# A change to a kernel

A Trainium2 kernel in Tile. Each change is traced through the code before it is run; then its result is given, and at the end why.

## The inputs

From the reference program:

~~~python
D_MODEL = 1024
BATCH = 1
SEQ = 128
DEPTH = 2
DEC_BATCH = 1
DEC_SEQ = 512
PAST_LEN = 128
GRID_W = 64
HEAD_DIM = 64
A_HEADS = 8
A_KV = 2
WINDOW = 128
B_HEADS = 4
B_DIM = 128
C_HEADS = 4
C_DK = 128
C_DV = 128
D_HEADS = 8
D_KV = 2
D_FF = 2816
Q_BLOCK = 128
MLSTM_CHUNK = 64
HGRN_CHUNK = 32
ROPE_THETA = 10000.0
N_EVEN = (DEPTH + 1) // 2
N_ODD = DEPTH // 2
ALPHA = (2 * DEPTH) ** 0.25
BETA = (8 * DEPTH) ** -0.25
EVEN_SIZES = (A_HEADS * HEAD_DIM, A_KV * HEAD_DIM, A_KV * HEAD_DIM,
              B_HEADS * B_DIM, B_HEADS * B_DIM, B_HEADS * B_DIM, 4 * B_HEADS, B_HEADS * B_DIM)
ODD_SIZES = (C_HEADS * C_DK, C_HEADS * C_DK, C_HEADS * C_DK, C_HEADS * C_DV, C_HEADS * C_DV,
             D_HEADS * HEAD_DIM, D_KV * HEAD_DIM, D_KV * HEAD_DIM)
EVEN_OUT = A_HEADS * HEAD_DIM + B_HEADS * B_DIM
ODD_OUT = C_HEADS * C_DV + D_HEADS * HEAD_DIM
NEG_INF = -1e30
F32 = jnp.float32
kernel_name = 'hybrid_diffusion_prefix_step'
~~~

The reference program's inputs, by name, type and shape:

~~~text
x_prompt: float32 [1, 128, 1024]
x_sample: float32 [1, 512, 1024]
c: float32 [1, 1024]
cache_a_k: float32 [1, 1, 128, 2, 64]
cache_a_v: float32 [1, 1, 128, 2, 64]
state_b_C: float32 [1, 1, 2, 4, 128, 128]
state_b_n: float32 [1, 1, 2, 4, 128]
state_b_m: float32 [1, 1, 2, 4]
state_c_S: float32 [1, 1, 2, 4, 128, 128]
cache_d_k: float32 [1, 1, 128, 2, 64]
cache_d_v: float32 [1, 1, 128, 2, 64]
c_ctx: float32 [1024]
ada_w: float32 [2, 1024, 9216]
ada_b: float32 [2, 9216]
ln_g: float32 [2, 3, 1024]
ln_b: float32 [2, 3, 1024]
ffn_w1: float32 [2, 2, 1024, 2816]
ffn_w3: float32 [2, 2, 1024, 2816]
ffn_w2: float32 [2, 2, 2816, 1024]
w_in_even: float32 [1, 1024, 2832]
w_out_even: float32 [1, 1024, 1024]
a_sink: float32 [1, 2, 4]
b_gate_bias: float32 [1, 4, 4]
b_norm_g: float32 [1, 4, 128]
w_in_odd: float32 [1, 1024, 3328]
w_out_odd: float32 [1, 1024, 1024]
c_lb_logits: float32 [2, 512]
c_norm_g: float32 [1, 4, 128]
d_q_norm: float32 [1, 64]
d_k_norm: float32 [1, 64]
~~~

## The kernel

This version passes the check below. Parts that the changes do not touch are left out, as marked.

~~~python
from contextlib import ExitStack
from itertools import islice
import numpy as np
import concourse.bass as bass
import concourse.tile as tile
from concourse import mybir
F32 = mybir.dt.float32
F32R = mybir.dt.float32r
I32 = mybir.dt.int32
U8 = mybir.dt.uint8
AF = mybir.ActivationFunctionType
ALU = mybir.AluOpType
AX = mybir.AxisListType
PSUM = bass.MemoryType.PSUM
P = 128
D = 1024
KD = 8
NS = 512
NT = 640
# ... lines 20 to 27 left out
NEG = -1e30
# ... lines 29 to 31 left out
class Arena:
    def __init__(self, t):
        self.t, self.pos = t, 0
    def take(self, n):
        self.pos += n
        return self.t[:, self.pos - n:self.pos]
class Net:
# ... lines 39 to 48 left out
        self.fp = pool("fp", 12)
# ... lines 50 to 57 left out
    XN, HN = KD * NT + 16, 2 * KD * NT
# ... lines 59 to 68 left out
    VN, YN, FN = 2048, 1284, 384
    def vt(self, shape, dtype=F32, name="v"):
        return self.cut(self.vp.tile([P, self.VN], dtype, tag="v", name=name), shape)
    def yt(self, shape, dtype=F32, name="y"):
        return self.cut(self.yp.tile([P, self.YN], dtype, tag="y", name=name), shape)
# ... lines 74 to 76 left out
    def ft(self, n=384, name="f"):
        return self.fp.tile([P, self.FN], F32, tag="f", name=name)[:, :n]
    def sm(self, n, tag):
        return self.small.tile([P, n], F32, tag=tag, name=tag)
# ... lines 81 to 86 left out
    def bank(self, tag, name="ps"):
        return self.psum.tile([P, 512], F32, tag=tag, name=name)
    def pm(self, name="pm"):
        return self.bank("m", name)
    def act(self, out, in_, func=AF.Copy, **k):
        return self.nc.scalar.activation(out=out, in_=in_, func=func, **k)
    def tt(self, out, in0, in1, op):
        return self.nc.vector.tensor_tensor(out=out, in0=in0, in1=in1, op=op)
    def ts(self, out, in0, s1, op0, s2=None, op1=None):
        k = {} if op1 is None else {"op1": op1}
        return self.nc.vector.tensor_scalar(out=out, in0=in0, scalar1=s1, scalar2=s2, op0=op0, **k)
    def stt(self, out, in0, s, in1, op0, op1):
        return self.nc.vector.scalar_tensor_tensor(out=out, in0=in0, scalar=s, in1=in1, op0=op0, op1=op1)
    def mm(self, out, lhsT, rhs, start=True, stop=True):
        return self.nc.tensor.matmul(out=out, lhsT=lhsT, rhs=rhs, start=start, stop=stop)
    def tr(self, out, in_):
        self.nc.tensor.transpose(out, in_, self.ident[:in_.shape[0], :in_.shape[0]])
    def split(self, hi, lo, x):
        self.act(hi, x)
        self.tt(lo, x, hi.bitcast(F32), ALU.subtract)
# ... lines 107 to 112 left out
    def unit(self, srcs, shape, pool=None):
        nc = self.nc
        raw = self.rawp.tile([P, 1024], F32, tag="raw", name="raw")
        letters = "abc"[:len(shape)]
        pat = f"p ({' '.join(letters)}) -> p {' '.join(letters)}"
        view = lambda t: t.rearrange(pat, **dict(zip(letters, shape)))
        for sel, src in srcs:
            nc.sync.dma_start(out=view(raw)[sel], in_=src)
        w = (self.vp.tile([P, 2, 1024], F32R, tag="v", name="wv") if pool == "v" else
             self.wp.tile([P, 2, 1024], F32R, tag="w", name="w"))
        self.split(w[:, 0], w[:, 1], raw)
        return view(w[:, 0]), view(w[:, 1])
    def col_unit(self, src, c0, pool=None):
        al = slice(None)
        return self.unit([(al, src[:, c0:c0 + P].rearrange("(k p) c -> p k c", p=P))], (KD, P), pool)
    def row_unit(self, src, pool=None):
        return self.unit([(slice(None), src)], (D,), pool)
    def pair_units(self, src, c0, c1):
        al = slice(None)
        return [self.unit([((al, al, j), src[q * 512:(q + 1) * 512, c:c + P].rearrange("(k p) c -> p k c", p=P))
                           for j, c in enumerate((c0, c1))], (4, 2, P)) for q in range(2)]
    def fill(self, n):
        self.due += n
        while self.due >= 1:
            self.due -= 1
            if self.filler is not None and next(self.filler, None) is None:
                self.filler = None
    def step(self, n=1):
        for _ in range(n):
            if self.pend is not None and next(self.pend, None) is None:
                self.pend = None
    def setup(self):
        nc, i = self.nc, self.i
        c = self.const
        self.ident = c.tile([P, P], F32, name="ident")
        nc.sync.dma_start(out=self.ident, in_=i["c_ident"])
        self.ones = c.tile([P, 1], F32, name="ones")
# ... lines 150 to 163 stand in the diff
                ("c", i["c"].rearrange("o (k p) -> (o k) p", p=P)),
                ("ada_b0", i["ada_b"][0].rearrange("(k p) -> k p", p=P)),
                None,
                ("ada_b1", i["ada_b"][1].rearrange("(k p) -> k p", p=P)),
                None,
                ("ln_g", i["ln_g"].rearrange("l s (k p) -> (l s k) p", p=P)),
# ... lines 170 to 177 left out
        pos = 0
        for row in rows:
            if row is None:
                pos = -(-pos // P) * P
                continue
            name, ap = row
            self.voff[name] = pos
            blk, off = divmod(pos, P)
            n = ap.shape[0]
            nc.scalar.dma_start(out=self.stage[off:off + n, blk * P:(blk + 1) * P], in_=ap)
            pos += n
# ... lines 189 to 191 left out
    def vectors(self, b):
        ps = self.pm()
        c = slice(b * P, (b + 1) * P)
        self.tr(ps[:, :P], self.stage[:, c])
# ... lines 196 to 199 left out
    def load_x(self, hf):
        nc = self.nc
        for t in CHUNKS[hf]:
            src = self.i["x_sample"][0, t * P:(t + 1) * P] if t < 4 else self.i["x_prompt"][0]
# ... lines 204 to 212 left out
    def start(self, out):
# ... lines 214 to 234 left out
        late = None
        for m in range(KD):
            raw = self.vt((2, KD, P), F32, "rawa")
            acc = [self.ft(2 * P, "acc") for _ in range(3)]
            for part in range(2):
                c0 = part * D + m * P
# ... lines 241 to 253 left out
            late = m, raw, acc
# ... lines 255 to 271 left out
    def ada(self, out, l, s, parts):
# ... lines 273 to 275 left out
        for part in parts:
            for h in range(2):
                c0 = (3 * s + part) * D + h * 512
# ... lines 279 to 287 left out
                tr = self.rawp.tile([P, 1024], F32, tag="raw", name="acct")
# ... lines 289 to 292 left out
        ps = self.pm()[:, :np_ * 16]
# ... lines 294 to 296 left out
        pv = ps.rearrange("p (a h c m) -> p a h c m", a=np_, h=2, c=2)
# ... lines 298 to 321 left out
    def norm(self, hf, sums, gb, agb, spill, out=False):
# ... lines 323 to 327 left out
        pv = self.pm("pst")
# ... lines 329 to 341 left out
        nm = self.sm(4, "nmr")
        self.stt(nm[:, :nch], mean, -1.0, rs[:, :nch], ALU.mult, ALU.mult)
        pr, pn = self.pm("prs"), self.pm("pnm")
# ... lines 345 to 411 left out
    def ffn(self, l, j, mod, tail):
        row = lambda f: self.row_unit(self.i["ffn_w2"][l, j, f * P:(f + 1) * P], "v")
# ... lines 414 to 420 left out
        for n in PIECES[:-1]:
            acts, ws = [], []
            fs = list(range(f0, f0 + n))
            while fs:
                grp = fs[:2] if self.pend is not None else fs[:1]
# ... lines 426 to 429 left out
                gs = [self.pair("g") for _ in grp]
                for hf in range(2):
                    self.ffn_a(us, gs, hf)
                    if hf == 0:
                        self.step(20)
                        load(grp[-1] + 1)
                        for f in grp:
                            ws.append(row(f))
                acts += gs
            while self.gate:
# ... lines 440 to 443 left out
        fs = list(range(f0, NF))
# ... lines 445 to 447 left out
        acts = [self.pair("g") for f in fs]
        ws = [row(f) for f in fs]
        self.fill(1000)
        self.ffn_a(us, acts, 0)
        tail(0, self.out_half(ws, acts, 0, mod, True))
        self.ffn_a(us[::-1], acts[::-1], 1)
# ... lines 454 to 465 stand in the diff
            for n, ((wh, wl), evac) in enumerate(lst):
                p = self.bank(("a1", "b")[n % 2], "pj")
                self.mm3(p[:, :b - a], [(wh[:, k], wl[:, k], self.hh[:, k, a:b], self.hl[:, k, a:b]) for k in range(KD)])
                for rest in late:
                    rest()
                late = [r for r in [evac(hf, p[:, :b - a])] if callable(r)]
# ... lines 472 to 474 left out
        for rest in late:
            rest()
    def proj_pair(self, w, c0, c1, evac):
        us = self.pair_units(w, c0, c1)
        for t in range(5):
            p = self.bank("a1", "pn")
            o = p[:, :256]
            c = slice(t * P, (t + 1) * P)
            for k in range(KD):
                wh, wl = (u[:, k % 4].rearrange("p a b -> p (a b)") for u in us[k // 4])
                self.mm(o, self.hh[:, k, c], wh, k == 0, False)
# ... lines 486 to 491 stand in the diff
        self.nc.vector.stream_shuffle(out=t2, in_=src, mask=[(j + 16) % 32 for j in range(32)])
        self.tt(t1, src, cs[:, 0, o0:o0 + n], ALU.mult)
        self.nc.gpsimd.tensor_tensor(out=t2, in0=t2, in1=cs[:, 1, o0:o0 + n], op=ALU.mult)
        self.nc.gpsimd.tensor_tensor(out=out, in0=t1, in1=t2, op=ALU.add)
    def att_keys(self, kk, kT, g):
        p0, o0 = 64 * g, 64 * (1 - g)
        kh, kl = kk[:, 0], kk[:, 1]
        for n in range(2):
            c = slice(384 * n, 384 * n + 384)
            src = kT[n][p0:p0 + 64]
            self.act(kh[p0:p0 + 64, c], src)
            self.act(kh[o0:o0 + 64, c], src)
            self.tt(kl[p0:p0 + 64, c], src, kh[p0:p0 + 64, c].bitcast(F32), ALU.subtract)
            self.tt(kl[o0:o0 + 64, c], src, kh[p0:p0 + 64, c].bitcast(F32), ALU.subtract)
    def att_values(self, kT, c_k, c_v, vT, ov):
        nc = self.nc
        ctx = self.ft(256, "ctx")
        nc.sync.dma_start(out=ctx[:, 0:P], in_=c_k.rearrange("t g d -> t (g d)"))
        nc.sync.dma_start(out=ctx[:, P:2 * P], in_=c_v.rearrange("t g d -> t (g d)"))
# ... lines 511 to 524 stand in the diff
            for n, t in enumerate(ch):
                self.tr(ps[:, n * P:(n + 1) * P], vT[hf][:, n * P:(n + 1) * P])
            vs = self.ft(len(ch) * P, "vs")
            self.act(vs, ps[:, :len(ch) * P])
            for n, t in enumerate(ch):
                put(t if t < 4 else 5, vs[:, n * P:(n + 1) * P])
                if t == 4:
                    nc.sync.dma_start(out=ov.rearrange("t g d -> t (g d)"), in_=vs[:, n * P:(n + 1) * P])
        return vv
    def out_rows(self, src, dst):
        ps = self.pm()
        self.tr(ps[:, :P], src)
        st = self.ft(P, "st")
        self.act(st, ps[:, :P])
        self.nc.sync.dma_start(out=dst, in_=st)
    def q_stack(self, st, q):
        for hd in range(2):
            p0, o0 = 64 * hd, 64 * (1 - hd)
            for (a, b), qh in zip(HALVES, q):
                src = qh[p0:p0 + 64]
# ... lines 545 to 664 stand in the diff
        a, b = HALVES[hf]
        k = len(ch)
        ss = self.sm(4, "ss")
        for n, c in enumerate(ch):
            self.act(self.ft(P, "junk"), hs[c], AF.Square, accum_out=ss[:, n:n + 1])
        self.ts(ss[:, :k], ss[:, :k], 1.0 / 128.0, ALU.mult, 1e-6, ALU.add)
        rs = self.sm(4, "hrs")
        nc.gpsimd.tensor_tensor(out=rs[:, :k], in0=ss[:, :k], in1=self.mhalf[:, :k], op=ALU.pow)
        ps = self.pm("ho")
        for n, c in enumerate(ch):
            yn = self.ft(P, "yn")
            self.stt(yn, hs[c], rs[:, n:n + 1], gate[:, c], ALU.mult, ALU.mult)
            self.tr(ps[:, n * P:(n + 1) * P], yn)
        y = self.ft(b - a, "yh")
        self.act(y, ps[:, :b - a], scale=g)
        self.split(yt[0][:, a:b], yt[1][:, a:b], y)
    def out_group(self, wo, grp, acts, mod, tail=None):
        ws = [self.row_unit(wo[(4 * grp + f) * P:(4 * grp + f + 1) * P]) for f in range(4)]
        for hf in range(2):
            s = self.out_half(ws, acts, hf, mod, tail is not None, "a1")
            if tail is not None:
                self.step(10)
                tail(hf, s)
    def pairs(self, src, vs):
        out = []
        for n, v in enumerate(vs):
            out.append(self.pair("yp", v))
            self.split(*out[-1], src[:, n])
        return out
    @staticmethod
    def weave(*gens):
        gens = list(gens)
        while gens:
            for e in list(gens):
                for _ in range(e[1]):
                    if next(e[0], e) is e:
                        gens.remove(e)
                        break
    def even(self, mod, tail):
# ... lines 704 to 706 left out
        t = [self.vt((2048,), F32, "rows") for _ in range(2)]
        t = [u[:, n * NT:(n + 1) * NT] for u in t for n in range(3)]
        t.append(self.rawp.tile([P, 1024], F32, tag="raw", name="rows")[:, :NT])
        rows = self.mlstm_rows(mc, t, w)
        gates = next(rows)
        E = Arena(self.wp.tile([P, self.VN], F32, tag="w", name="E"))
        er = [E.take(512) for _ in range(2)]
        self.cossin = E.take(1024).rearrange("p (a b) -> p a b", a=2)
        nc.sync.dma_start(out=self.cossin, in_=i["c_rope"])
        kT = [self.ft(384, "kT") for _ in range(2)]
        vT = [self.ft(b - a, "vT") for a, b in HALVES]
# ... lines 718 to 728 left out
        room = head_room(0, self.yt((5 * (P + 1),), F32, "va"))
        cols = self.mlstm_cols(room, 0)
        ahead = cols[:2]
        self.proj_group([gates, (self.col_unit(w, 512, "v"), ev_rope(kT)),
                         (self.col_unit(w, 640, "v"), lambda hf, p: self.act(vT[hf], p))] +
                        [(self.col_unit(w, c0), ev) for c0, ev in ahead])
# ... lines 735 to 753 stand in the diff
            for n, q in enumerate(qs):
                self.proj(w, (2 * g + n) * P, ev_rope(q), "v" if g == 0 else None)
            return qs
# ... lines 757 to 765 stand in the diff
            vas = self.vt((2048,), F32, "va")
            for h in range(1, 4):
# ... lines 768 to 774 stand in the diff
            return [(self.mlstm_head(n, heads[n], [ar.take(NT) for _ in range(3)] + [ar.take(NS)], yb, n % 2 == 1, *st), 1)
                    for n in (h, h + 1)]
        ya = self.pairs(yds[0], (False, False)) + self.pairs(yds[1][:, 0:1], (False,))
        ar = Arena(self.xpool.tile([P, self.XN], F32, tag="x", name="xarena"))
        self.weave(*both(ar, 0), (proj, 1))
        ya += self.pairs(yds[1][:, 1:2], (True,))
        self.new_x(True)
        ar = Arena(self.hpool.tile([P, self.HN], F32, tag="h", name="harena"))
        self.weave(*both(ar, 2))
        self.out_group(wo, 0, ya, mod)
        self.new_h()
        self.out_group(wo, 1, yb, mod, tail)
    def mlstm_rows(self, mc, t, w):
        nc, i = self.nc, self.i
        raw = mc.take(P).rearrange("p (k c) -> p k c", k=KD)
# ... lines 790 to 793 left out
        gbias = mc.take(1)
        nc.gpsimd.memset(gbias, 0.0)
        m0 = mc.take(1)[0:64]
        nc.gpsimd.memset(m0, 0.0)
        for q, src in enumerate((0, 2, 1, 3)):
            r = raw[:, :, 4 * src:4 * src + 4]
            self.split(wgv[:, 0, :, 32 * q:32 * q + 4], wgv[:, 1, :, 32 * q:32 * q + 4], r)
            nc.sync.dma_start(out=gbias[32 * q:32 * q + 4], in_=i["b_gate_bias"][0, src].rearrange("(h o) -> h o", o=1))
# ... lines 802 to 805 left out
        ma = mc.take(NT)
        mu = ma[0:64]
        def evac(hf, p):
            a, b = HALVES[hf]
            self.act(gi[:, a:b], p[0:64], AF.Identity, bias=gbias[0:64])
            self.act(z[:, a:b], p[64:128], AF.Identity, bias=gbias[64:128])
        yield (wgv[:, 0], wgv[:, 1]), evac
        self.act(e, z, AF.Abs)
        self.act(e, e, AF.Exp, scale=-1.0)
        self.ts(u, e, 1.0, ALU.add)
        self.ts(d, u, -1.0, ALU.add, 1e-30, ALU.max)
        nc.vector.reciprocal(out=d, in_=d)
# ... lines 818 to 838 left out
        scan(out=mu[B, NS - 1::-1], data0=D0[B, NS - 1::-1], data1=rt[B, NS - 1::-1], initial=m0[B],
             op0=ALU.add, op1=ALU.max)
        mp = mc.take(5)[0:64]
        nc.gpsimd.memset(mp, 0.0)
        mn = mc.take(5)[0:64]
        nc.gpsimd.memset(mn, 0.0)
        self.tt(mn[F], bc[F, P - 1::P], mu[F, P - 1::P], ALU.add)
        self.tt(mn[B], bc[B, ::P], mu[B, ::P], ALU.add)
# ... lines 847 to 851 left out
        self.tt(c5(e), mp[:, :, None].to_broadcast([64, 5, P]), c5(mu), ALU.subtract)
        self.act(ma[64:128], e, AF.Exp)
        self.tt(gi, bc, mu, ALU.add)
        self.act(rt[64:128], gi, AF.Exp, scale=-1.0)
# ... lines 856 to 858 left out
        col = mc.take(80).rearrange("p (c q) -> p c q", c=5)
        for hf, ch in enumerate(CHUNKS):
            ps = self.pm()
            for n, c in enumerate(ch):
                self.tr(ps[:, n * P:(n + 1) * P], rt[:, c * P:(c + 1) * P])
            pv = ps[:, :len(ch) * P].rearrange("p (c q r) -> p c q r", q=4, r=32)
            for n, c in enumerate(ch):
                self.act(col[:, c].rearrange("p (q r) -> p q r", q=4), pv[:, n, :, 0:4])
        tri = mc.take(2 * P).rearrange("p (a b) -> p a b", a=2)
        nc.sync.dma_start(out=tri, in_=i["c_tri"])
        nident = mc.take(64)[0:64]
        self.ts(nident, self.ident[0:64, 0:64], -1.0, ALU.mult)
        self.mrows = ma, col, tri, nident
    def mlstm_cols(self, ar, h):
        sl = lambda t, hf: t[:, HALVES[hf][0]:HALVES[hf][1]]
        return [(768 + h * P, lambda hf, p: self.act(sl(ar[0], hf), p)),
                (1280 + h * P, lambda hf, p: self.act(sl(ar[1], hf), p, scale=BSCALE))]
    def mlstm_in(self, ar, cols, w, h, heads):
        nc = self.nc
# ... lines 878 to 892 stand in the diff
        c5 = lambda t: t.rearrange("p (c t) -> p c t", c=5)
        kn, hs, W = c5(temps[0]), c5(kT), temps[1:3]
        qps = (temps[3], qT)
        for hf, ch in enumerate(CHUNKS):
            ps = self.pm()
            for n, c in enumerate(ch):
                self.tr(ps[:, n * P:(n + 1) * P], kT[:, c * P:(c + 1) * P])
            self.act(kn[:, ch[0]:ch[-1] + 1], ps[:, :len(ch) * P].rearrange("p (c t) -> p c t", t=P))
        ws = self.sm(10, "ws").rearrange("p (a b) -> p a b", a=2)
        for hf, ch in enumerate(CHUNKS):
            a, b = HALVES[hf]
            kq = self.bank("a2", "kq")
            for n, c in enumerate(ch):
                cc = slice(c * P, (c + 1) * P)
                self.mm(kq[:, n * P:(n + 1) * P], kT[:, cc], qT[:, cc])
            for dr in range(2):
                r = 32 * dr + h
                nmu = self.bank("b", "nmu")
                self.mm(nmu[:, :b - a], nident[:, r:r + 1].to_broadcast([64, P]), ma[0:64, a:b])
                for n, c in enumerate(ch):
                    self.stt(W[dr][:, c * P:(c + 1) * P], nmu[:, n * P:(n + 1) * P], col[:, c, 4 * dr + h:4 * dr + h + 1],
                             tri[:, dr], ALU.add, ALU.min)
                self.act(W[dr][:, a:b], W[dr][:, a:b], AF.Exp)
                last = P - 1 if dr == 0 else 0
                nc.vector.tensor_copy(out=ws[:, dr, ch[0]:ch[-1] + 1],
                                      in_=W[dr][:, a:b].rearrange("p (c t) -> p c t", t=P)[:, :, last])
                self.tt(W[dr][:, a:b], W[dr][:, a:b], kq[:, :b - a], ALU.mult)
            yield
        dec = self.sm(8, "dec").rearrange("p (a b) -> p a b", a=2)
        for dr in range(2):
            r = 32 * dr + h
            last = P - 1 if dr == 0 else 0
            for hf in range(2):
                a, b = (0, 384) if hf == 0 else (384, 512)
                ab = self.pm("ab")
                self.mm(ab[:, :b - a], self.ident[64:128, 64 + r:64 + r + 1].to_broadcast([64, P]), ma[64:128, a:b])
                self.tt(qps[dr][:, a:b], qT[:, a:b], ab[:, :b - a], ALU.mult)
                nc.vector.tensor_copy(out=dec[:, dr, a // P:b // P],
                                      in_=ab[:, :b - a].rearrange("p (c t) -> p c t", t=P)[:, :, last])
        two = lambda name: self.ft(2 * P + 4, name).rearrange("p (a b) -> p a b", a=2)
# ... lines 933 to 937 left out
        for n in range(5):
            cs = (n, 3 - n) if n < 4 else (4, 4)
            num = self.bank("b", "num")[:, :2 * P + 2].rearrange("p (a b) -> p a b", a=2)
            for dr, c in enumerate(cs):
                cc = slice(c * P, (c + 1) * P)
# ... lines 943 to 946 left out
            den = self.sm(4, "bden")
            self.act(den[:, 0:2], num[:, :, P], AF.Abs)
            self.tt(den[:, 0:2], den[:, 0:2], em[:, e0:e1 + (1 if e1 > e0 else -1):e1 - e0], ALU.max)
            nc.vector.reciprocal(out=den[:, 2:4], in_=den[:, 0:2])
            for dr, c in enumerate(cs):
                if n < 2 or n == 4 and dr == 0:
                    self.act(hs[:, c], num[:, dr, 0:P], scale=den[:, 2 + dr:3 + dr])
                else:
                    self.stt(hs[:, c], num[:, dr, 0:P], den[:, 2 + dr:3 + dr], hs[:, c], ALU.mult, ALU.add)
            if n != 3:
                kw = two("kw")
                dC = self.pm("dC")[:, :2 * P + 2].rearrange("p (a b) -> p a b", a=2)
# ... lines 959 to 961 left out
                C2 = two("C2")
                if n < 4:
                    for dr, c in enumerate(cs):
                        self.stt(C2[:, dr, 0:P + 1], C[:, dr, 0:P + 1], dec[:, dr, c:c + 1], dC[:, dr], ALU.mult, ALU.add)
# ... lines 966 to 972 left out
            yield
        yb.append(self.pair("yb", in_v))
        yt = yb[-1]
        for hf in range(2):
            self.head_out([hs[:, c] for c in range(5)], so, self.v("b_norm_g", h, 1), yt, hf)
    def odd(self, mod, tail):
        nc, i = self.nc, self.i
# ... lines 980 to 986 stand in the diff
        hsel, bsel, gq, room5 = Z.take(2), Z.take(P)[0:2], Z.take(2), Z.take(NT)
        nc.sync.dma_start(out=hsel, in_=i["c_hsel"])
        nc.sync.dma_start(out=bsel, in_=i["c_bsel"])
        for j in range(2):
            nc.sync.dma_start(out=gq[64 * j:64 * j + 64, 0:1], in_=i["d_q_norm"].rearrange("o p -> p o"))
            nc.sync.dma_start(out=gq[64 * j:64 * j + 64, 1:2], in_=i["d_k_norm"].rearrange("o p -> p o"))
        kT = [self.ft(384, "kT") for _ in range(2)]
        vT = [self.ft(b - a, "vT") for a, b in HALVES]
        def normed(c0, dst, which, pool=None):
            segs = (((0, 384, 0),), ((0, P, 0), (P, 2 * P, dst[1].shape[-1] - P)))
            def ev(hf, p):
# ... lines 998 to 1002 left out
                sq = self.ft(b - a, "qsq")
                self.act(sq, p, AF.Square)
                pv = self.bank("a2", "qss")
                for n in range(len(ch)):
                    self.mm(pv[:, 2 * n:2 * n + 2], sq[:, n * P:(n + 1) * P], hsel)
                rs, rp = self.sm(6, "qrs"), self.sm(6, "qrp")
                self.ts(rs[:, :nch], pv[:, 0:nch], 1e-6, ALU.add)
                nc.gpsimd.tensor_tensor(out=rp[:, :nch], in0=rs[:, :nch], in1=self.mhalf[:, 0:nch], op=ALU.pow)
                def rest():
                    pt = self.bank("a2", "qrt")
                    for n in range(len(ch)):
                        self.tr(pt[0:2, n * P:(n + 1) * P], rp[:, 2 * n:2 * n + 2])
                    rr = self.ft(b - a, "rr")
                    self.act(rr[0:2], pt[0:2, :b - a])
                    pb = self.bank("a2", "qrb")
                    self.mm(pb[:, :b - a], bsel, rr[0:2])
                    for s, e, o in segs[hf]:
                        d = dst[hf][:, o:o + e - s]
                        self.stt(d, d, gq[:, which:which + 1], pb[:, s:e], ALU.mult, ALU.mult)
# ... lines 1022 to 1024 left out
            return self.col_unit(w, c0, pool), ev
        q0 = [self.ft(e - a, "q") for a, e in HALVES]
        room = [t[:, n] for t in (self.yt((2, NT), F32, "hi") for _ in range(2)) for n in range(2)] + [room5]
        cols = self.hgrn_cols(room, 0, lb)
        ahead = cols[:1]
        self.proj_group([normed(3072, kT, 1, "v"), (self.col_unit(w, 3200, "v"), lambda hf, p: self.act(vT[hf], p)),
                         normed(2560, q0, 0, "v")] + [(self.col_unit(w, c0), ev) for c0, ev in ahead])
        self.out_rows(kT[1][:, 256:384], self.o["new_cache_d_k"][0, 0].rearrange("t g d -> t (g d)"))
        vv = self.att_values(kT, i["cache_d_k"][0, 0], i["cache_d_v"][0, 0], vT, self.o["new_cache_d_v"][0, 0])
        yds = [self.yt((2, NT), F32, "yd") for _ in range(2)]
        def queries(g):
            qs = [q0] if g == 0 else []
# ... lines 1037 to 1043 stand in the diff
                while len(room) < 5:
                    t = self.vt((2048,), F32, "hi")
                    room += [t[:, n * NT:(n + 1) * NT] for n in range(3)]
# ... lines 1047 to 1053 stand in the diff
        nc.gpsimd.tensor_copy(out=lmask, in_=wide)
        yc = []
        def both(room, h):
            return [(self.hgrn_head(n, heads[n], room[n - h], yc, lmask, n == 3), 1) for n in (h, h + 1)]
        yd = self.pairs(yds[0], (False, False)) + self.pairs(yds[1][:, 0:1], (False,))
        ar = Arena(self.xpool.tile([P, self.XN], F32, tag="x", name="xarena"))
        wr = [Arena(self.wp.tile([P, self.VN], F32, tag="w", name="hw")) for _ in range(2)]
        self.weave(*both(([ar.take(2 * NT) for _ in range(2)] + [ar.take(NT) for _ in range(2)],
                          [a.take(2 * NT) for a in wr] + [a.take(NT) for a in wr]), 0), (proj, 1))
        yd += self.pairs(yds[1][:, 1:2], (True,))
        self.new_x(True)
        ar = Arena(self.hpool.tile([P, self.HN], F32, tag="h", name="harena"))
        self.weave(*both([[ar.take(2 * NT) for _ in range(2)] + [ar.take(NT) for _ in range(2)] for _ in range(2)], 2))
        self.out_group(wo, 1, yd, mod)
        self.new_h()
        self.out_group(wo, 0, yc, mod, tail)
    def lower_bound(self):
        nc = self.nc
        e = self.sm(8, "lbe").rearrange("p (l h) -> p l h", l=2)
        lg = self.v("c_lb", 0, 8).rearrange("p (l h) -> p l h", l=2)
        m = self.sm(4, "lbm")
        self.tt(m, lg[:, 0], lg[:, 1], ALU.max)
        self.tt(e, lg, m[:, None, :].to_broadcast([P, 2, 4]), ALU.subtract)
        self.act(e, e, AF.Exp)
        lb = self.sm(8, "lb").rearrange("p (l h) -> p l h", l=2)
        self.tt(m, e[:, 0], e[:, 1], ALU.add)
        nc.vector.reciprocal(out=m, in_=m)
        self.tt(lb[:, 0], e[:, 1], m, ALU.mult)
        self.ts(lb[:, 1], lb[:, 0], -1.0, ALU.mult, 1.0, ALU.add)
        return lb
    def hgrn_cols(self, room, h, lb):
        qT, f0, f1 = room[0:3]
# ... lines 1086 to 1089 left out
        def evf(f):
            def ev(hf, p):
                a, b = HALVES[hf]
                self.act(f[:, a:b], p, AF.Sigmoid)
                self.ts(f[:, a:b], f[:, a:b], lb[:, 1, h:h + 1], ALU.mult, lb[:, 0, h:h + 1], ALU.add)
            return ev
        return [(h * P, evq), (512 + h * P, evf(f1)), (1024 + h * P, evf(f0))]
    def hgrn_in(self, room, cols, w, h, heads):
# ... lines 1098 to 1112 stand in the diff
        Q, K = (t.rearrange("p (d t) -> p d t", d=2) for t in temps[0:2])
        S, kcs = qT, temps[2:4]
        for pl in (1, 0):
            nc.gpsimd.tensor_scalar(out=K[:, pl], in0=ft[pl], scalar1=-1.0, scalar2=1.0, op0=ALU.mult, op1=ALU.add)
            self.tt(Q[:, pl], qT, ft[pl], ALU.mult)
        kc = kcs[1]
        self.tt(kc, K[:, 0], K[:, 1], ALU.add)
        D = self.ft(160, "diag").rearrange("p (c t) -> p c t", c=5)
        blocks = [(c, r, slice(c * P + 32 * r, c * P + 32 * r + 32)) for c in range(5) for r in range(4)]
        ps = self.bank("a2", "lv")[:, :160].rearrange("p (c t) -> p c t", c=5)
# ... lines 1123 to 1125 left out
        tb = list(ft)
        for lev in range(7):
            hh = 1 << lev
            nb = NT // (2 * hh)
            halves = lambda t: t.rearrange("p (n two h) -> p n two h", two=2, h=hh)
            if lev < 5:
# ... lines 1132 to 1135 left out
                ps = self.bank("a2", "lv")[:, :160].rearrange("p (c t) -> p c t", c=5)
                for c, r, cc in blocks:
                    rhs = bass.AP(tensor=qb.tensor, offset=qb.offset + cc.start,
                                  ap=[qb.ap[0], [2 * hh, 32 // (2 * hh)], [NT + hh, 2], [1, hh]])
                    self.mm(ps[32 * r:32 * r + 32, c], kc[:, cc], rhs)
                nc.vector.copy_predicated(out=D, mask=lmask[:, lev, None, :].to_broadcast([P, 5, 32]), data=ps)
            else:
                if lev == 5:
                    full = [self.bank(t, "full")[:, :b - a].rearrange("p (c t) -> p c t", t=P) for t, (a, b) in zip(("a2", "b"), HALVES)]
                    for hf, ch in enumerate(CHUNKS):
                        for r in range(4):
                            c = slice(32 * r, 32 * r + 32)
                            self.mm(full[hf][c, :, c], self.ident[:, c], D[:, ch[0]:ch[-1] + 1])
                for hf, ch in enumerate(CHUNKS):
                    for n, c in enumerate(ch):
                        for o in range(0, P, 2 * hh):
                            fst, snd = slice(o, o + hh), slice(o + hh, o + 2 * hh)
                            at = lambda t: slice(c * P + t.start, c * P + t.stop)
# ... lines 1154 to 1179 left out
        st = [[None] * 4 for _ in range(2)]
        for d in range(2):
            dr = 1 - d
            room = [self.ft(384, "state") for _ in range(2)]
            room = [room[0][:, n * P:(n + 1) * P] for n in range(3)] + [room[1][:, n * P:(n + 1) * P] for n in range(2)]
            s0 = room[0]
# ... lines 1186 to 1191 left out
            for n, c in enumerate(order[:3]):
                self.stt(room[n + 1], s0, tb[d][:, c:c + 1], ps[:, n], ALU.mult, ALU.add)
                s0 = st[d][order[n + 1]] = room[n + 1]
# ... lines 1195 to 1211 left out
        yt = yc[-1]
        for hf in range(2):
            self.head_out(o, gt, self.v("c_norm_g", h, 1), yt, hf)
    def run(self, upto=6):
# ... lines 1216 to 1231 left out
        for n, (l, s) in enumerate(subs):
            last = n == len(subs) - 1
# ... lines 1234 to 1237 left out
            def tail(hf, sums):
# ... lines 1239 to 1254 left out
def consts():
# ... lines 1256 to 1261 left out
    pos = np.where((p % 64 < 32)[:, None], (t // 64)[None], (t % 64)[None]).astype(f)
# ... lines 1263 to 1265 left out
    band = np.stack([np.where(b >= a, 0.0, NEG), np.where(b <= a, 0.0, NEG)], 1).astype(f)
# ... lines 1267 to 1291 left out
    for name, shape in _OUTS:
# ... lines 1293 to 1298 left out
~~~

## The check

Each version is built for the chip and then run in the instruction-level simulator with its race detector on. The run must end, and the outputs must be finite and agree with the reference within bounds. A version can fail by a data race, a semaphore race, a deadlock, NaN or inf, wrong values, a read of memory that it has not written, or a refusal by the build. The simulator fills memory that was never written with NaN and refuses most reads of bytes that still belong to an earlier tile. Tile gives a tile its slot at its first write; tiles of one tag take their slots in the order in which the code first writes them, while other ready work may be reordered; a deadlock over slots is found when the kernel is built. The race detector takes semaphore waits and drains, with what follows from them, as order. Queue order serves between TensorE's matmuls and transposes, except in the row-tile case below; on another engine it does not order a compute instruction's write after an earlier compute instruction's read, whatever the distance. It also counts as data races, when nothing orders them, two engines on one PSUM bank and 32-partition quadrant, reads included; two matmuls from different row tiles of one tiling mode into one bank and quadrant; and two Pool instructions in which different Q7 cores both read or both write the same 16 partitions, the cores being counted from each operand's start partition. A wait on an engine's compute instruction covers its earlier compute instructions. Most reads of SBUF or PSUM bytes last written under another tensor's name are refused, padding included.

## Change 1, to the kernel above

~~~diff
--- before.py
+++ after.py
@@ -150,14 +150,8 @@
         nc.vector.memset(self.ones, 1.0)
         self.fold = c.tile([P, 32], F32, name="fold")
         nc.vector.tensor_reduce(out=self.fold, in_=self.ident.rearrange("p (a b) -> p b a", b=32), axis=AX.X, op=ALU.add)
-        self.minus = c.tile([P, 32], F32, name="minus")
-        nc.vector.memset(self.minus, -1.0)
         self.mean_w = c.tile([P, 1], F32, name="mean_w")
         nc.vector.memset(self.mean_w, 1.0 / D)
-        self.sel = c.tile([64, P], F32R, name="sel")
-        nc.gpsimd.memset(self.sel.bitcast(F32), 0.0)
-        for r in (0, 32):
-            nc.gpsimd.memset(self.sel[r:r + 1].bitcast(F32), 1.0)
         self.mhalf = c.tile([P, 64], F32, name="mhalf")
         nc.vector.memset(self.mhalf, -0.5)
         rows = [("c_ctx", i["c_ctx"].rearrange("(k p) -> k p", p=P)),
@@ -454,12 +448,16 @@
         s = self.out_half(ws, acts, 1, mod, True)
         self.step(10)
         tail(1, s)
-    def proj(self, w, c0, evac, pool=None):
+    def proj(self, *a):
+        for _ in self.proj_steps(*a):
+            pass
+    def proj_steps(self, w, c0, evac, pool=None):
         wh, wl = self.col_unit(w, c0, pool)
         for hf, (a, b) in enumerate(HALVES):
             p = self.bank("a1", "pj")
             self.mm3(p[:, :b - a], [(wh[:, k], wl[:, k], self.hh[:, k, a:b], self.hl[:, k, a:b]) for k in range(KD)])
             evac(hf, p[:, :b - a])
+            yield
     def proj_group(self, lst):
         late = []
         for hf, (a, b) in enumerate(HALVES):
@@ -486,6 +484,7 @@
                 self.mm(o, self.hl[:, k, c], wh, False, False)
                 self.mm(o, self.hh[:, k, c], wl, False, k == KD - 1)
             evac(t, o.rearrange("p (a b) -> p a b", a=2))
+            yield
     def rope(self, out, src, o0, n):
         cs = self.cossin
         t1, t2 = self.ft(n, "t1"), self.ft(n, "t2")
@@ -511,14 +510,9 @@
         ps = self.pm()
         self.tr(ps[:, :P], ctx[:, 0:P])
         self.act(kT[1][:, P:2 * P], ps[:, :P])
-        vv = [self.yt((6, 192), F32R, "vals") for _ in range(2)]
-        for n in range(2):
-            nc.gpsimd.memset(vv[n][:, :, 64:128].bitcast(F32), 1.0 - n)
-        outer = lambda n, d: bass.AP(tensor=vv[n].tensor, offset=vv[n][:, d, 0:1].offset,
-                                     ap=[vv[n].ap[0], [128, 2], [1, 64]])
+        vv = [self.yt((6, P), F32R, "vals") for _ in range(2)]
         def put(d, src):
-            src = src.rearrange("p (a b) -> p a b", a=2)
-            self.split(outer(0, d), outer(1, d), src)
+            self.split(vv[0][:, d], vv[1][:, d], src)
         put(4, ctx[:, P:2 * P])
         for hf, ch in enumerate(CHUNKS):
             ps = self.pm()
@@ -545,120 +539,116 @@
                 self.act(st[p0:p0 + 64, hd, a:b], src, scale=QSCALE)
                 self.stt(st[o0:o0 + 64, hd, a:b], src, QSCALE, st[p0:p0 + 64, hd, a:b].bitcast(F32),
                          ALU.mult, ALU.subtract)
-    def att_max(self, q, ks, pieces, mask, sink, R):
+    def att_probs(self, q, ks, tiles, masks, nsink, room, out):
         nc = self.nc
-        kh, kl = ks
-        nk = sum(e - s for s, e in pieces)
-        mx = self.sm(8, "mx")
-        if nk > 512:
-            tail = self.bank("a2", "s2")
-            s = pieces[-1][1] - P
+        mx, nm, su = self.sm(8, "mx"), self.sm(4, "nm"), self.sm(12, "su")
+        def scores(o, hd, t0, t1):
+            for n, k in enumerate(ks):
+                self.mm(o, q[:, hd], k[:, t0 * P:t1 * P], n == 0, n == 1)
+        def minus(c):
+            if nsink is None:
+                self.ts(nm[:, c], mx[:, c], -1.0, ALU.mult)
+            else:
+                self.stt(nm[:, c], mx[:, c], -1.0, nsink[:, c], ALU.mult, ALU.min)
+        two = []
+        if len(tiles) == 1:
+            p = self.bank("a2", "s1")
             for hd in range(4):
-                o = tail[:, hd * P:(hd + 1) * P]
-                self.mm(o, q[:, hd], kh[:, s:s + P], True, False)
-                self.mm(o, q[:, hd], kl[:, s:s + P], False, True)
-            nc.vector.tensor_reduce(out=mx[:, 4:8], in_=tail.rearrange("p (a b) -> p a b", a=4), op=ALU.max, axis=AX.X)
-        w = min(nk, 512)
+                scores(p[:, hd * P:(hd + 1) * P], hd, tiles[0], tiles[0] + 1)
+            nc.vector.tensor_reduce(out=mx[:, 0:4], in_=p.rearrange("p (a b) -> p a b", a=4), op=ALU.max, axis=AX.X)
+            minus(slice(0, 4))
+            for hd in range(4):
+                r = room[hd][0][:, 0:P]
+                self.act(r, p[:, hd * P:(hd + 1) * P], AF.Exp, bias=nm[:, hd:hd + 1], accum_out=su[:, hd:hd + 1])
+                out.append([r])
+            yield
+        else:
+            for hd in range(4):
+                pos, parts, at = 0, [], []
+                for r in room[hd]:
+                    ts = tiles[pos:pos + r.shape[-1] // P]
+                    pos += len(ts)
+                    if not ts:
+                        break
+                    n = len(parts)
+                    p = self.bank(("a2", "b")[n if len(room[hd]) > 1 else hd % 2], "s1")
+                    o = 0
+                    while o < len(ts):
+                        e = o + 1
+                        while e < len(ts) and ts[e] == ts[e - 1] + 1:
+                            e += 1
+                        scores(p[:, o * P:e * P], hd, ts[o], ts[e - 1] + 1)
+                        o = e
+                    p = p[:, :len(ts) * P]
+                    if masks and n == 0:
+                        v = p.rearrange("p (a b) -> p a b", b=P)[:, masks[0]]
+                        self.tt(v, v, masks[1], ALU.add)
+                    nc.vector.tensor_reduce(out=mx[:, 4 * n + hd:4 * n + hd + 1], in_=p, op=ALU.max, axis=AX.X)
+                    parts.append((p, r[:, :len(ts) * P]))
+                    at += [r[:, i * P:(i + 1) * P] for i in range(len(ts))]
+                c = slice(hd, hd + 1)
+                if len(parts) > 1:
+                    self.tt(mx[:, c], mx[:, c], mx[:, 4 + hd:5 + hd], ALU.max)
+                minus(c)
+                for n, (p, r) in enumerate(parts):
+                    self.act(r, p, AF.Exp, bias=nm[:, c], accum_out=su[:, 4 * n + hd:4 * n + hd + 1])
+                if len(parts) > 1:
+                    two.append(hd)
+                out.append(at)
+                if hd % 2 == 1:
+                    yield
+        if two:
+            a, b = two[0], two[-1] + 1
+            self.tt(su[:, a:b], su[:, a:b], su[:, 4 + a:4 + b], ALU.add)
+        if nsink is not None:
+            self.tt(su[:, 8:12], nm, nsink, ALU.subtract)
+            self.act(su[:, 8:12], su[:, 8:12], AF.Exp)
+            self.tt(su[:, 0:4], su[:, 0:4], su[:, 8:12], ALU.add)
+        nc.vector.reciprocal(out=su[:, 4:8], in_=su[:, 0:4])
         for hd in range(4):
-            p = self.bank("a2", "s1")
-            pos = 0
-            for s, e in pieces:
-                e = min(e, s + w - pos)
-                o = p[:, pos:pos + e - s]
-                self.mm(o, q[:, hd], kh[:, s:e], True, False)
-                self.mm(o, q[:, hd], kl[:, s:e], False, True)
-                pos += e - s
-            if mask is not None:
-                self.tt(p[:, :mask.shape[-1]], p[:, :mask.shape[-1]], mask, ALU.add)
-            nc.vector.tensor_reduce(out=mx[:, hd:hd + 1], in_=p[:, :w], op=ALU.max, axis=AX.X)
-        if nk > 512:
-            self.tt(mx[:, 0:4], mx[:, 0:4], mx[:, 4:8], ALU.max)
-        if sink is not None:
-            self.tt(mx[:, 0:4], mx[:, 0:4], sink, ALU.max)
-        row = self.bank("a2", "row")
-        for n in range(2):
-            dg = self.ft(2 * P, "dg")
-            nc.gpsimd.tensor_tensor(out=dg.rearrange("p (a b) -> p a b", a=2),
-                                    in0=self.ident[:, None, :].to_broadcast([P, 2, P]),
-                                    in1=mx[:, 2 * n:2 * n + 2, None].to_broadcast([P, 2, P]), op=ALU.mult)
-            self.mm(row[0:32, 2 * P * n:2 * P * (n + 1)], self.minus, dg)
-        self.act(R[0:32], row[0:32])
-        self.tt(R[32:64], row[0:32], R[0:32].bitcast(F32), ALU.subtract)
-        if sink is None:
-            return None
-        es = []
-        for n in range(2):
-            e = self.ft(2 * P, "es")
-            for hd in range(2):
-                self.act(e[0:32, hd * P:(hd + 1) * P], row[0:32, (2 * n + hd) * P:(2 * n + hd + 1) * P], AF.Exp,
-                         bias=sink[0:32, 2 * n + hd:2 * n + hd + 1])
-            es.append(self.fp.tile([P, self.FN], F32R, tag="f", name="esr")[:, :2 * P])
-            self.act(es[n][0:32], e[0:32])
-            self.tt(es[n][32:64], e[0:32], es[n][0:32].bitcast(F32), ALU.subtract)
-        return es
-    def att_out(self, g, j, q, ks, vv, tiles, bands, R, es, er, pr, yd):
-        kh, kl = ks
-        pv = self.pm("pv")
-        vc = slice(64 * g, 64 * g + P)
+            n = len(tiles)
+            for r in room[hd]:
+                w = min(n, r.shape[-1] // P)
+                n -= w
+                if w:
+                    self.ts(r[:, :w * P], r[:, :w * P], su[:, 4 + hd:5 + hd], ALU.mult)
+    def att_out(self, g, j, tiles, probs, vv, pr, yd):
+        pv = self.pm("pv")[0:64]
+        vc = slice(64 * g, 64 * g + 64)
         last = len(tiles) - 1
         for n, t in enumerate(tiles):
-            ps = self.bank("b", "sT")
-            o = ps.rearrange("p (a b) -> p a b", a=4)
-            c = slice(t * P, (t + 1) * P)
-            self.mm(o, kh[:, c], q, True, False)
-            self.mm(o, kl[:, c], q, False, False)
-            if bands[n] is not None:
-                self.mm(o, self.ident_r, bands[n][:, None, :].to_broadcast([P, 4, P]), False, False)
-            self.mm(ps, self.sel, R[0:64], False, True)
-            e, (hi, lo) = er[n % 2], pr[n % 2]
-            self.act(e, ps, AF.Exp)
-            self.split(hi, lo, e)
+            ps = self.bank("b", "pT")
+            for hd in range(4):
+                self.tr(ps[:, hd * P:(hd + 1) * P], probs[hd][n])
+            hi, lo = pr[n % 2]
+            self.split(hi, lo, ps)
             self.mm(pv, vv[0][:, t, vc], hi, n == 0, False)
             self.mm(pv, vv[0][:, t, vc], lo, False, False)
-            self.mm(pv, vv[1][:, t, vc], hi, False, n == last and es is None)
-        if es is not None:
-            for n in range(2):
-                self.mm(pv[:, 2 * P * n:2 * P * (n + 1)], self.sel_mid[:, vc], es[n][0:64], False, n == 1)
-        y0, s0 = 64 * g, 64 * (1 - g)
-        for n in range(2):
-            rc = self.ft(2 * P, "rc")
-            self.nc.vector.reciprocal(out=rc[y0:y0 + 64], in_=pv[s0:s0 + 64, 2 * P * n:2 * P * (n + 1)])
-            for hd in range(2):
-                c = slice((2 * n + hd) * P, (2 * n + hd + 1) * P)
-                self.tt(yd[64 * hd:64 * hd + 64, n, j * P:(j + 1) * P], pv[y0:y0 + 64, c],
-                        rc[y0:y0 + 64, hd * P:(hd + 1) * P], ALU.mult)
-    def attention(self, kT, vv, queries, spec, yds, er, sink=None):
+            self.mm(pv, vv[1][:, t, vc], hi, False, n == last)
+        pv = pv.rearrange("p (n hd t) -> p hd n t", n=2, hd=2)
+        for hd in range(2):
+            self.act(yd[64 * hd:64 * hd + 64, :, j * P:(j + 1) * P], pv[:, hd])
+    def attention(self, kT, vv, queries, spec, yds, room, nsink=None):
         ar = Arena(self.xpool.tile([P, self.XN], F32R, tag="x", name="att"))
         st = ar.take(4 * NT).rearrange("p (a b) -> p a b", a=4)
         kk = ar.take(2 * 768).rearrange("p (a b) -> p a b", a=2)
-        Rs = [ar.take(512) for _ in range(2)]
         pr = self.wp.tile([P, 2, 2, 512], F32R, tag="w", name="pr")
         pr = [(pr[:, n, 0], pr[:, n, 1]) for n in range(2)]
         ks = kk[:, 0], kk[:, 1]
-        late = None
         qs = queries(0)
         for n in range(10):
             g, j = divmod(n, 5)
             if j == 0:
-                if late is not None:
-                    late()
-                    late = None
                 self.att_keys(kk, kT, g)
                 for b in range(2):
                     self.q_stack(st[:, 2 * b:2 * b + 2], qs[b])
-            pieces, mask, bands = spec[j]
-            q = st[:, :, j * P:(j + 1) * P]
-            tiles = [t for s, e in pieces for t in range(s // P, e // P)]
-            sk = None if sink is None else sink[:, 4 * g:4 * g + 4]
-            es = self.att_max(q, ks, pieces, mask, sk, Rs[n % 2])
-            if late is not None:
-                late()
-            late = (lambda *a: lambda: self.att_out(*a))(
-                g, j, q, ks, vv, tiles, bands or [None] * len(tiles), Rs[n % 2], es, er, pr, yds[g])
+            tiles, masks = spec[j]
+            probs = []
+            yield from self.att_probs(st[:, :, j * P:(j + 1) * P], ks, tiles, masks,
+                                      None if nsink is None else nsink[:, 4 * g:4 * g + 4], room, probs)
             if n == 4:
                 qs = queries(1)
-            yield
-        late()
+            self.att_out(g, j, tiles, probs, vv, pr, yds[g])
     def head_out(self, hs, gate, g, yt, hf):
         nc = self.nc
         ch = CHUNKS[hf]
@@ -735,19 +725,11 @@
         self.out_rows(kT[1][:, 256:384], self.o["new_cache_a_k"][0, 0].rearrange("t g d -> t (g d)"))
         vv = self.att_values(kT, i["cache_a_k"][0, 0], i["cache_a_v"][0, 0], vT, self.o["new_cache_a_v"][0, 0])
         bm = self.modp.tile([P, 1024], F32, tag="acc", name="bm", bufs=1)
-        nc.gpsimd.memset(bm[:, P:2 * P], 0.0)
-        nc.sync.dma_start(out=bm[:, 0:P], in_=i["c_band"][:, 0])
-        nc.sync.dma_start(out=bm[:, 2 * P:3 * P], in_=i["c_band"][:, 1])
-        sink = bm[:, 3 * P:3 * P + 8]
-        nc.sync.dma_start(out=sink, in_=i["a_sink"].rearrange("o g h -> o (g h)").to_broadcast([P, 8]))
-        fr = [self.fp.tile([P, self.FN], F32R, tag="f", name="fr") for _ in range(2)]
-        right, left, self.ident_r = fr[0][:, 0:P], fr[0][:, P:2 * P], fr[0][:, 2 * P:3 * P]
-        self.act(right, bm[:, 0:P])
-        self.act(left, bm[:, 2 * P:3 * P])
-        self.act(self.ident_r, self.ident)
-        self.sel_mid = fr[1][0:64, 0:192]
-        nc.gpsimd.memset(self.sel_mid.bitcast(F32), 0.0)
-        nc.gpsimd.tensor_copy(out=self.sel_mid[:, 64:128], in_=self.sel[:, 0:64])
+        nc.sync.dma_start(out=bm[:, 0:2 * P], in_=i["c_band"].rearrange("p a b -> p (a b)"))
+        band = bm[:, 0:2 * P].rearrange("p (a b) -> p a b", a=2)
+        nsink = bm[:, 2 * P:2 * P + 8]
+        nc.sync.dma_start(out=nsink, in_=i["a_sink"].rearrange("o g h -> o (g h)").to_broadcast([P, 8]))
+        self.ts(nsink, nsink, -1.0, ALU.mult)
         yds = [self.yt((2, NT), F32, "yd") for _ in range(2)]
         def queries(g):
             qs = [[self.ft(e - a, "q") for a, e in HALVES] for _ in range(2)]
@@ -757,9 +739,10 @@
         spec = []
         for j in range(4):
             lo, hi = max(0, j - 1), min(4, j + 2)
-            bands = [left if t < j else right if t > j else None for t in range(lo, hi)] + [None]
-            spec.append(([(lo * P, hi * P), (512, 640)], bm[:, (lo - j + 1) * P:(hi - j + 1) * P], bands))
-        spec.append(([(640, 768)], None, None))
+            masks = ((slice(1, 2), band[:, 1:2]) if j == 0 else (slice(0, 1), band[:, 0:1]) if j == 3 else
+                     (slice(0, 3, 2), band))
+            spec.append((list(range(lo, hi)) + [4], masks))
+        spec.append(([5], None))
         heads = []
         def projections(room, cols):
             yield from self.mlstm_in(room, cols, w, 0, heads)
@@ -768,7 +751,9 @@
                 room = head_room(h, vas)
                 yield from self.mlstm_in(room, self.mlstm_cols(room, h), w, h, heads)
         proj = projections(room, cols[len(ahead):])
-        self.weave((self.attention(kT, vv, queries, spec, yds, er, sink), 1), (rows, 1), (islice(proj, 9 - len(ahead)), 1))
+        room = [[er[0]], [er[1]], [bm[:, 384:896]], [self.ft(384, "pq"), bm[:, 896:1024]]]
+        self.weave((self.attention(kT, vv, queries, spec, yds, room, nsink), 1), (rows, 1),
+                   (islice(proj, 5 + 2 * 9), 1))
         st = self.mrows
         yb = []
         def both(ar, h):
@@ -878,15 +863,13 @@
         qT, kT = ar[0:2]
         so, va = (t.rearrange("p (c t) -> p c t", c=5) for t in ar[2:4])
         for col in cols:
-            self.proj(w, *col)
-            yield
+            yield from self.proj_steps(w, *col)
         def ev(t, p):
             self.act(va[:, t, 0:P], p[:, 0])
             self.act(so[:, t], p[:, 1], AF.Sigmoid)
-        self.proj_pair(w, 1792 + h * P, 2320 + h * P, ev)
         nc.gpsimd.memset(va[:, :, P:P + 1], 1.0)
         heads.append((qT, kT, va, so))
-        yield
+        yield from self.proj_pair(w, 1792 + h * P, 2320 + h * P, ev)
     def mlstm_head(self, h, ins, temps, yb, in_v, ma, col, tri, nident):
         nc, i = self.nc, self.i
         qT, kT, va, so = ins
@@ -980,7 +963,7 @@
         w, wo = i["w_in_odd"][0], i["w_out_odd"][0]
         lb = self.lower_bound()
         E = Arena(self.wp.tile([P, self.VN], F32, tag="w", name="E"))
-        er = [E.take(512) for _ in range(2)]
+        er = [E.take(256) for _ in range(4)]
         self.cossin = E.take(1024).rearrange("p (a b) -> p a b", a=2)
         nc.sync.dma_start(out=self.cossin, in_=i["c_rope"])
         Z = Arena(self.modp.tile([P, 1024], F32, tag="acc", name="oc", bufs=1))
@@ -1037,7 +1020,7 @@
             new = [[self.ft(e - a, "q") for a, e in HALVES] for _ in range(len(qs), 2)]
             self.proj_group([normed(2560 + (2 - len(new) + 2 * g + n) * P, q, 0, None if g else "v") for n, q in enumerate(new)])
             return qs + new
-        spec = [([(0, 640)], None, None)] * 4 + [([(640, 768)], None, None)]
+        spec = [([0, 1, 2, 3, 4], None)] * 4 + [([5], None)]
         heads = []
         def projections(room, cols):
             for h in range(4):
@@ -1047,7 +1030,8 @@
                 yield from self.hgrn_in(room[:5], cols or self.hgrn_cols(room, h, lb), w, h, heads)
                 room, cols = room[5:], None
         proj = projections(room, cols[len(ahead):])
-        self.weave((self.attention(kT, vv, queries, spec, yds, er), 1), (islice(proj, 12 - len(ahead)), 1))
+        room = [[self.ft(384, "pq"), r] for r in er]
+        self.weave((self.attention(kT, vv, queries, spec, yds, room), 1), (islice(proj, 2 * 2 + 5 + 2 * 11), 1))
         lmask = self.fp.tile([P, 4 * self.FN], U8, tag="f", name="lmask")[:, :160].rearrange("p (a b) -> p a b", a=5)
         wide = self.rawp.tile([P, 1024], I32, tag="raw", name="wide")[:, :160].rearrange("p (a b) -> p a b", a=5)
         nc.sync.dma_start(out=wide, in_=i["c_lmask"])
@@ -1098,15 +1082,13 @@
         qT, f0, f1 = room[0:3]
         v, gt = (r.rearrange("p (c t) -> p c t", c=5) for r in room[3:5])
         for n, col in enumerate(cols):
-            self.proj(w, *col, "v" if h == 0 and n < 2 else None)
-            yield
+            yield from self.proj_steps(w, *col, "v" if h == 0 and n < 2 else None)
         def evv(t, p):
             self.act(v[:, t], p[:, 0])
             self.act(gt[:, t], p[:, 1], AF.Sigmoid)
             self.tt(gt[:, t], gt[:, t], p[:, 1], ALU.mult)
-        self.proj_pair(w, 1536 + h * P, 2048 + h * P, evv)
         heads.append((qT, (f0, f1), v, gt))
-        yield
+        yield from self.proj_pair(w, 1536 + h * P, 2048 + h * P, evv)
     def hgrn_head(self, h, ins, temps, yc, lmask, in_v):
         nc, i = self.nc, self.i
         qT, ft, v, gt = ins
~~~

### Trace

**Step 1, the hunks.**
- Setup: drops `minus` and `sel`.
- `proj` drains a new generator, `proj_steps`, that yields per half; `proj_pair` yields per tile. Both hold tag "w" (or "v") units across a yield, with bank "a1".
- `att_values`: `vv` shrinks to `(6, P)` in tag "y"; the ones columns go.
- `att_max` becomes `att_probs` (banks "a2" and "b"; small tags "mx", "nm", "su"; probabilities in `room`).
- `att_out`: transposes into "b", output in `pv[0:64]` on "m".
- `attention`: `late` and `Rs` go, and `att_probs` yields inside.
- `even`: `bm` layout, `nsink`, `masks`, `room`, islice 23. `odd`: `er` 4×256, four "pq" tiles in tag "f", islice 31.
- `mlstm_in`, `hgrn_in`: `heads.append` comes before the pair.

**Step 2, removed names.** Printed users of `self.sel`, `self.minus`, `ident_r` and `sel_mid` all lie in removed lines. Most of `norm` is left out, so a use there cannot be read.

**Step 3, space inside the arenas.** `E`: 2·512+1024 = 2048 in even, 4·256+1024 = 2048 in odd, and VN is 2048. The x arena takes 4·640+1536 = 4096 of 5136. `vals` needs 768 of 1284. `bm` has band 0:256, `nsink` 256:264, room 384:896 and 896:1024. Nothing overlaps.

**Step 4, even masks.** For j=0, tiles are [0,1,4] and `band[:, 1:2]` goes on index 1, tile j+1. The old mask put zeros on tile 0 and c_band[:,1] on tile 1, which agrees. For j=1, tiles [0,1,2,4] get bands 0 and 1 on indices 0 and 2. For j=3, tiles [2,3,4] get band 0 on index 0. The slice `0:3:2` needs three tiles in part 0: a 512 room holds four and `pq` holds three, so it stays in range. Both sides are [P,2,P], with only `v` in PSUM among the inputs.

**Step 5, `att_probs` by hand.** Even, j=1, hd=0: one room, four tiles. `scores` runs columns 0:384 and then tile 4 at 384:512 of one bank. Each region finishes its start and stop pair before the next region's start, so clearing the bank's written-bits harms no open sum. For hd=3, parts are three tiles on "a2" and one on "b"; `mx[:,7]` is merged into `mx[:,3]`, and `two=[3]` adds su[7] to su[3]. At j=0 hd=3 has three tiles, `if not ts: break` fires, and `two` is empty. In odd every head has 3+2 tiles and su 4:8 is fully written before the add. At j=4 one bank has four 128-column regions, and su 0:4 is all written. Is su 4:8 read unwritten? In even only column 7 is read, after `accum_out` wrote it; `reciprocal` then writes 4:8.

**Step 6, sink.** `nsink` is −sink; `min(-mx, -sink)` is −max. `nm - nsink` is sink−max, whose exponential is added to the sum. The algebra holds. The scaling loop covers n tiles: 4 as 3+1, 5 as 3+2.

**Step 7, `att_out`.** `probs[hd][n]` is F32 [P,128]; four transposes with the F32 `ident` fill 512 columns of "b". `split` reads that bank on ScalarE, then on VectorE; the subtract needs `hi`, so the two engines' reads are ordered. The product has lhsT [128,64], moving [128,512] and output on partitions 0:64, with `start` at n=0 and stop on the last product. Column order (2n+hd)·P matches the old code, and `p (n hd t) -> p hd n t` gives [64,2,128] on both sides of the copy. Contraction is 128 rows everywhere, so no row tiles differ.

**Step 8, values.** `put` writes tiles 4, 0..3 and 5, all six, into hi and lo under their own tiles. `spec` asks only for 0..5. Keys 0:768 come from `kT[0]` 384 and `kT[1]` 384, with context at tile 4.

**Step 9, can units held across a yield deadlock tag "w"?** The danger is `queries(1)`, which needs new "w" slots while `E` and `pr` are live. Attention yields 2·4+1 = 9 times before it, so it runs in attention's tenth call, after nine projection steps. Even: head 0 has no columns left, so its pair is 5 steps; head 1's two columns give 4. Nine ends exactly after the second column's last half, and head 1's pair is not begun. Odd: `cols[1:]` gives 2·2 = 4, plus pair 5, again nine, ending after the pair. No unit is part-used at that point. The pool's depth is left out, but the simultaneous set there stays as it was. Elsewhere `E`, `pr` and two pair units were already live together.

**Step 10, islice totals.** Even: 5+9+9 = 23. Odd: 9+11+11 = 31. Both end after head 2's pair, as 7 and 11 did before. Head 3 stays for the second weave, whose calls read `heads[0]` and `heads[1]`. Appending early publishes handles only; heads 2 and 3 are read after that weave has drained.

**Step 11, tag "f", 12 slots.** Odd is worse: `kT` 2, four `pq`, four new `q` tiles make 10 during `queries(1)`. The old `q` tiles end with `q_stack` at n=0 and `vT` ended in `att_values`. Temporaries are `sq`, then `rr`, then perhaps `t1` and `t2`. `sq` is freed by the `pv` matmuls, and `rr` by the `pb` matmul. Two slots serve them in turn. Lines 998 to 1002 and 1022 to 1024 are left out; a third simultaneous temporary there would be the risk, and none is printed. Even holds one `pq` where `fr` held two.

**Step 12, second weaves.** Projections now take 9 or 11 steps beside the heads, so a head's `yb` or `yc` pair may be written before head 3's last buffers. Those pairs outlive the weave either way, and the `temps` that `both` hands to the heads lie in arenas. In odd, `wr` 2 plus pair 2 gives four "w" tiles, as before. No cycle appears in the printed lines.

**Step 13, name capture.** `room` is reassigned after `projections(room, ...)` bound its argument, and `both` takes its own parameter. Nothing printed captures the new list.

**Step 14, weighing.** No fault was followed to failure. The riskiest new access is the four long-lived `pq` tiles beside `queries(1)` in odd; the count 2+4+4 with two-slot temporaries closes it as far as printed. The held "w" units close by the nine-step alignment. The forecast is that the version passes, with slot deadlock the main remaining doubt.

Verdict before the run: it passes the check (chance of passing: 79 in 100).

### Result

The version passed the check. It also gave the right result on a Trainium2 chip.

## Why change 1 passed

A near version read memory that it had not written, or went out of bounds:

~~~text
RuntimeError: Attempt to read data for sbuf tensor su_6042 (id: 538) accessed memory that's partially uninitialized
~~~

From that version to this one:

~~~diff
--- before.py
+++ after.py
@@ -551,5 +551,5 @@
             else:
                 self.stt(nm[:, c], mx[:, c], -1.0, nsink[:, c], ALU.mult, ALU.min)
-        nparts = 1
+        two = []
         if len(tiles) == 1:
             p = self.bank("a2", "s1")
@@ -593,10 +593,12 @@
                 for n, (p, r) in enumerate(parts):
                     self.act(r, p, AF.Exp, bias=nm[:, c], accum_out=su[:, 4 * n + hd:4 * n + hd + 1])
-                nparts = len(parts)
+                if len(parts) > 1:
+                    two.append(hd)
                 out.append(at)
                 if hd % 2 == 1:
                     yield
-        if nparts > 1:
-            self.tt(su[:, 0:4], su[:, 0:4], su[:, 4:8], ALU.add)
+        if two:
+            a, b = two[0], two[-1] + 1
+            self.tt(su[:, a:b], su[:, a:b], su[:, 4 + a:4 + b], ALU.add)
         if nsink is not None:
             self.tt(su[:, 8:12], nm, nsink, ALU.subtract)
~~~

The easiest place to break is the sum over parts in `att_probs`. In `even`, `room` is uneven: heads 0 to 2 have one 512-column region, and head 3 has a 384-column tile plus `bm[:, 896:1024]`. At j=1 the tiles are [0,1,2,4], so heads 0 to 2 have one part and head 3 has two. `accum_out=su[:, 4 * n + hd:4 * n + hd + 1]` therefore writes columns 0 to 3 and column 7, and nothing has written columns 4, 5 and 6.

The near version kept `nparts = len(parts)`. The last head leaves it at 2, so `su[:, 4:8]` was added whole. Its message names `su_6042` as partially uninitialized. The message gives neither j nor the instruction. The only read of `su` that the repair changes is this add; that it failed at j=1 is likely by the code, since that is the first `even` block with four tiles.

This version records the heads in `two` and adds only `su[:, 4 + a:4 + b]`. That is column 7 in `even` at j=1 and 2, and 4:8 in `odd` for j=0 to 3, where every head has 3+2 tiles. With one part each, `two` stays empty. The range form suffices because the two-part heads are contiguous in both rooms. The rule comes from the message; the written columns come from the code.

The trace in hindsight. The forecast was right. Step 5 decided it: it asked whether su 4:8 is read unwritten and found that `even` reads only column 7 there before `reciprocal` fills 4:8. Step 9's count holds: nine yields before `queries(1)`, at a point where no unit is part-used in either block. The totals 23 and 31 also hold. The pass settles the doubts about slots for tags "w" and "f", and about a use of a dropped name in the unprinted part of `norm`. Steps 2, 9 and 11 rested partly on left-out lines, and step 9's "stays as it was" and step 12's "No cycle appears" were judgements, not slot-by-slot traces.

To carry over. When a change lets loop items split into different numbers of parts, check that the later combining step covers exactly the columns each item wrote, and does not take its range from the last item's count.
